# A change to a kernel

A Trainium2 kernel in raw Bass. Each change is traced through the code before it is run; then its result is given, and at the end why.

## The inputs

From the reference program:

~~~python
D_MODEL = 1024
BATCH = 1
SEQ = 256
DEPTH = 1
PLE_DIM = 256
MLA_HEADS = 8
MLA_NOPE_DIM = 64
MLA_ROPE_DIM = 32
MLA_V_DIM = 64
Q_LORA_RANK = 384
KV_LORA_RANK = 256
SB_HEADS = 8
SB_HEAD_DIM = 64
MLA_WIDTH = MLA_HEADS * MLA_V_DIM
SB_WIDTH = SB_HEADS * SB_HEAD_DIM
MIX_WIDTH = MLA_WIDTH + SB_WIDTH
IN_SPLITS = (Q_LORA_RANK,
             Q_LORA_RANK + KV_LORA_RANK,
             Q_LORA_RANK + KV_LORA_RANK + MLA_ROPE_DIM,
             Q_LORA_RANK + KV_LORA_RANK + MLA_ROPE_DIM + SB_WIDTH,
             Q_LORA_RANK + KV_LORA_RANK + MLA_ROPE_DIM + 2 * SB_WIDTH)
IN_COLS = Q_LORA_RANK + KV_LORA_RANK + MLA_ROPE_DIM + 3 * SB_WIDTH
ROPE_THETA = 10000.0
Q_BLOCK = 128
N_EXPERTS = 32
TOP_K = 4
D_FF = 1024
SWIGLU_LIMIT = 7.0
SWIGLU_ALPHA = 1.702
EXPERT_BLOCK = 128
RMS_EPS = 1e-6
MAX_POS_OFFSET = 4096
N_ATTN_HEADS = 8
HEAD_DIM = 64
D_ATTN = N_ATTN_HEADS * HEAD_DIM
MOBA_BLOCK = 256
MOBA_TOPK = 3
Q_CHUNK = 16
N_BUCKETS = 32
MAX_DISTANCE = 128
def setup_inputs(seed=0):
    out = dict(first_inputs(seed))
    for name, value in second_inputs(seed + 1).items():
        if name != "x":
            out[name + "_2"] = value
    return out
def setup_inputs(seed=0):
    import zlib
    import numpy as np
    out = dict(_drawn_inputs(seed))
    spreads = {}
    factors = {'b_gu': 8.0,
     'b_dn': 8.0,
     'g_ple': 6.768,
     'b_r_2': 23.438,
     'b_i_2': 8.0,
     'b_conv_ffn_2': 3.468}
    for name, (base, spread) in spreads.items():
        noise = np.random.default_rng([zlib.crc32(name.encode()), seed]).standard_normal(out[name].shape)
        drawn = base * np.exp(spread * noise) if base else spread * noise
        out[name] = __import__('jax').numpy.asarray(drawn.astype(out[name].dtype))
    for name, factor in factors.items():
        out[name] = (out[name] * factor).astype(out[name].dtype)
    return out
~~~

## The kernel

This version passes the check below. Parts that the changes do not touch are left out, as marked.

~~~python
import math
from contextlib import ExitStack
import numpy as np
import concourse.bass as bass
from concourse import mybir
F32 = mybir.dt.float32
F32R = mybir.dt.float32r
I32 = mybir.dt.int32
U32 = mybir.dt.uint32
ALU = mybir.AluOpType
ACT = mybir.ActivationFunctionType
AX = mybir.AxisListType
P = 128
T = 256
D = 1024
KD = D // P
NE = 32
CAP = 64
NSLOT = 8
SLOTW = 2048
NEG = -1.0e30
EPS = 1e-6
TWO_PI = 2.0 * math.pi
# ... lines 24 to 26 left out
MAGIC = 12582912.0
SBS = 64 ** -0.5
MLS = 96 ** -0.5
MORE = T // CAP - 1
OVX = 17
BDN = 5
EMB = 8
def bucket_table():
    oh = np.zeros((33, 512), np.float32)
    for m in range(512):
        n = 255 - m
        if n < 0:
            oh[32, m] = 1.0
            continue
        b = n if n < 16 else min(31, 16 + int(math.log(n / 16.0) / math.log(128 / 16) * 16 + 1e-9))
        oh[b, m] = 1.0
    return oh
def inv_freq_table():
    f = 10000.0 ** (-np.arange(0, 32, 2, dtype=np.float64) / 32)
    return f.astype(np.float32).reshape(1, 16)
class Events:
    def __init__(self, sem, **groups):
        self.sem, self.base, n = sem, {}, 0
        for name, k in groups.items():
            self.base[name] = n
            n += k
    def __getitem__(self, key):
        name, i = key
        return self.sem, self.base[name] + i + 1
class Steps:
    def __init__(self, sem):
        self.sem, self.n = sem, 0
    def up(self):
        self.n += 1
        return 1
    def now(self):
        return self.sem, self.n
class Banks:
    def __init__(self, full, out):
        self.full, self.out = full, out
        self.uses, self.next = [0] * 8, 0
    def take(self, b=None):
        if b is None:
            b = self.next
            self.next = (b + 1) % 8
        self.uses[b] += 1
        return b, self.uses[b] - 1
    def takes(self, n):
        return [self.take() for _ in range(n)]
    def out_before(self, use):
        return self.out[use[0]], use[1]
    def filled(self, use):
        return self.full[use[0]], use[1] + 1
    def emptied(self, use):
        return self.out[use[0]], use[1] + 1
def build_program(nc, I, out):
    ctx = ExitStack()
    with ctx:
        def sb(name, shape, dt=F32):
            return ctx.enter_context(nc.sbuf_tensor(name, shape, dt))
        def sem(name):
            return ctx.enter_context(nc.semaphore(name))
        def bc(ap, shape):
            return ap.broadcast_to(shape)
# ... lines 91 to 94 left out
        W = sb("W", [P, 2, 2, SLOTW], F32R)
        X = sb("X", [P, 2, KD, T], F32R)
# ... lines 97 to 103 left out
        ps = ctx.enter_context(nc.psum_tensor("ps", [P, 8, 512], F32))
        skew = nc.dram_tensor("skew", [8, 16, 512], F32, kind="Internal").ap()
        def ar(off, *shape):
            n = int(np.prod(shape))
            v = arena[:, off:off + n]
            if len(shape) == 2:
                v = v.rearrange("p (a b) -> p a b", a=shape[0])
            elif len(shape) == 3:
                v = v.rearrange("p (a b c) -> p a b c", a=shape[0], b=shape[1])
            return v
        def halves(buf):
            return (buf[:, 0:1024].rearrange("p (h k) -> p h k", h=8),
                    buf[:, 1024:3072].rearrange("p (h k) -> p h k", h=8))
# ... lines 117 to 129 left out
        SM, Z, L = ar(9216, 3072), ar(12288, 3072), ar(15360, 3072)
# ... lines 131 to 151 left out
        S = [x.bitcast(F32) for x in Sr]
# ... lines 153 to 170 left out
        wgu_o, wdn_o = ring[:, :, :], ring[:, 0:4, :].rearrange("p s (k n) -> p (s k) n", k=2)
        pp, prow2, pT, gfin = ar(0, 2, D), ar(9216, 2, 256), ar(9728, 2, T), ar(5120, 1024)
        Bb, PT3 = ar(0, 3072), ar(0, 3072)
        B0, B1 = halves(Bb)
# ... lines 175 to 185 left out
        av, tv = (uf[:, 1024 * i:1024 * i + 1024].rearrange("p (c t) -> p c t", c=4) for i in range(2))
        o2 = junk[:, 0, :].rearrange("p (t d) -> p t d", t=2)
        fT = ar(0, 22, T)
        tmp = [ar(5632 + 256 * i, T) for i in range(8)]
        rows, used = {}, [0, 0, 0, 0]
        col0 = (0, 88, 176, 264)
        staged = []
        def vec(name, k):
            if name == "g_final":
                return I[name].rearrange("(k p) -> k p", p=P)
            return I[name].rearrange("a (k p) -> (a k) p", p=P)
        def stage_row(tile, name, src, n):
            rows[name] = (tile, used[tile])
            staged.append((tile, stage[used[tile]:used[tile] + n, tile, :], src))
            used[tile] += n
        stage_row(3, "g_attn", vec("g_attn", 8), 8)
        for name, k in (("g_cq", 3), ("g_ckv", 2), ("g_out_mla", 4), ("g_out_sb", 4), ("g_moe", 8),
                        ("g_ple", 8), ("g_pre_mix_2", 8), ("b_conv_lru_2", 4), ("b_r_2", 4), ("b_i_2", 4),
                        ("lam_2", 4), ("g_pre_ffn_2", 8), ("g_final", 8)):
            stage_row(0, name, vec(name, k), k)
        stage_row(0, "w_conv_lru_2", I["w_conv_lru_2"].rearrange("a j (k p) -> (a j k) p", p=P), 16)
        stage_row(1, "w_conv_ffn_2", I["w_conv_ffn_2"][0, 0:2].rearrange("j (k p) -> (j k) p", p=P), 88)
        stage_row(2, "w_conv_ffn_2b", I["w_conv_ffn_2"][0, 2:3].rearrange("j (k p) -> (j k) p", p=P), 44)
        stage_row(2, "b_conv_ffn_2", vec("b_conv_ffn_2", 44), 44)
        n_staged = [sum(t == tile for t, _, _ in staged) for tile in range(4)]
        def col(name, k=0):
            tile, r = rows[name]
            c = col0[tile] + r + k
            return cols[:, c:c + 1]
        places = [ring[:, i, :] for i in range(NSLOT)] + [ar(12288 + 2048 * i, 2048) for i in range(3)] + [ar(0, 2048)]
        loads, count, held = [], [0] * len(places), {}
        turn = {"order": list(range(NSLOT)), "at": 0}
        def take_turns(order):
            turn["order"], turn["at"] = order, 0
        def load(src, n_cols, place=None, **shape):
            i = place
            if place is None:
                i = turn["order"][turn["at"] % len(turn["order"])]
                turn["at"] += 1
            dst = places[i][:, 0:n_cols]
            if shape:
                dst = dst.rearrange("p (a b) -> p a b", **shape)
            count[i] += 1
            loads.append((dst, src, i, held.get(i), count[i]))
            held[i] = len(loads) - 1
            return len(loads) - 1
        def slot(n, a=None):
            v = places[loads[n][2]]
            return v if a is None else v[:, 0:a[0] * a[1]].rearrange("p (a b) -> p a b", a=a[0])
        def kload(src, k0, nk, c0, nc_):
            return load(src[k0 * P:(k0 + nk) * P, c0:c0 + nc_].rearrange("(k p) n -> p k n", p=P), nk * nc_, a=nk)
        def cload(src, c0):
            return load(src[:, c0:c0 + 256].rearrange("(k p) n -> p k n", p=P), 2048, a=KD)
        w_in, w_o = I["w_in"][0], I["w_o"][0]
        L_a = [kload(w_in, k, n, 0, 672) for k, n in ((0, 3), (3, 3), (6, 2))]
        L_qk = [cload(w_in, 672 + 256 * j) for j in range(4)]
        L_v = [kload(w_in, 4 * j, 4, 1696, 512) for j in range(2)]
        L_uq = [kload(I["w_uq"][0], 0, 2, 0, 768), kload(I["w_uq"][0], 2, 1, 0, 768)]
        L_ukv = kload(I["w_ukv"][0], 0, 2, 0, 1024)
        L_o = {j: kload(w_o, 2 * j, 2, 0, 1024) for j in (2, 3, 0, 1)}
        L_gu, L_dn = {}, {}
        def load_gu(x):
            L_gu[x] = [load(I["w_gu"][0, x, k * P:(k + 1) * P, :], 2048, place=11 if (x, k) == (1, 3) else None)
                       for k in range(KD)]
        def load_dn(x):
            L_dn[x] = [kload(I["w_dn"][0, x], 2 * j, 2, 0, 1024) for j in range(4)]
        take_turns([0, 1, 2, 3, 8, 9, 10, 4, 5, 6, 7])
        load_gu(0)
        for x in range(1, NE):
            load_gu(x)
            load_dn(x - 1)
            if x == EMB:
                L_pp = kload(I["w_ple_proj"][0], 0, 2, 0, 1024)
        load_dn(NE - 1)
        first = (turn["at"]) % 11
        take_turns([i for i in turn["order"][first:] + turn["order"][:first] if i < NSLOT])
        L_pg = [kload(I["w_ple_gate"][0], 4 * (j % 2), 4, 512 * (j // 2), 512) for j in range(4)]
        w2 = I["w_in_2"][0]
        L2_xr = [cload(w2, 1536 + 256 * j) for j in range(2)]
        L2_qk = [cload(w2, 256 * j) for j in range(4)]
        L2_gr = [cload(w2, 2048 + 256 * j) for j in range(2)]
        L2_v = [kload(w2, 4 * j, 4, 1024, 512) for j in range(2)]
        L2_o = [kload(I["w_out_2"][0], 2 * j, 2, 0, 1024) for j in (2, 3, 0, 1)]
        wup = I["w_up_2"][0]
        L2_up = [cload(wup, half * 2816 + i * 256) for i in range(11) for half in range(2)]
        L2_dn = [kload(I["w_down_2"][0], 2 * j, 2, 0, 1024) for j in range(11)]
        SPL = (L_a + L_qk + L_v + L_uq + [L_ukv] + [L_o[j] for j in (2, 3, 0, 1)] + L_pg + L2_xr + L2_qk + L2_gr + L2_v + L2_o
               + L2_up + L2_dn)
        order = {n: s for s, n in enumerate(SPL)}
        s_land = [sem(f"s_land{i}") for i in range(len(places))]
        BK = Banks([sem(f"s_full{b}") for b in range(8)], [sem(f"s_out{b}") for b in range(8)])
        full, taken = BK.full, BK.out
        s_stage = [sem(f"s_stage{i}") for i in range(4)]
        (s_x0, s_x1, s_pos, s_inv, s_brt, s_oht, s_rel, s_wr, s_skew, s_bgu, s_bdn, s_p, s_gfin, s_B, s_wbd, s_gmix,
         s_gffn, s_end0, s_end1) = (
            sem("d_" + n) for n in ("x0", "x1", "pos", "inv", "brt", "oht", "rel", "wr", "skew", "bgu", "bdn", "p", "gfin",
                                    "B", "wbd", "gmix", "gffn", "out0", "out1"))
        s_x = [s_x0, s_x1]
        s_scat = sem("s_scattered")
        act_own, dve_own = sem("s_act_own"), sem("s_dve_own")
# ... lines 286 to 303 left out
        s_topd, s_tope = sem("s_top_shifted"), sem("s_top_exps")
        s_gate, s_mk, s_sel = sem("s_gate"), sem("s_mask"), sem("s_sel")
        s_uT = [sem("s_uT_dve"), sem("s_uT_act")]
        s_m1 = sem("s_most")
# ... lines 308 to 310 left out
        s_Ex = sem("s_one_hot")
        s_bhi, s_blo, s_yhi = sem("s_bias_hi"), sem("s_bias_lo"), sem("s_y_hi")
        s_lam = sem("s_lam_log")
        s_set, s_end = sem("s_set"), sem("s_end")
# ... lines 315 to 340 left out
        U_wm = takes(6)
        U_mo = takes(2)
        U_sT = takes(2)
        U_o = [takes(2) for _ in range(2)]
        U_mT = takes(2)
        U_uT = takes(4)
        U_r, U_l = take(), takes(2)
        U_pos = take()
        GB, LB, DB, TB = 4, 5, 6, 7
        U_gath = {(0, i): take(i) for i in range(4)}
        U_up, U_dn, U_turn, U_pT, U_gs = {}, {}, {}, {}, {}
        U_y, used_at = None, {}
        def plan_place(i):
            U_pT[i], U_gs[i] = take(TB), take(DB)
        def plan_down(x):
            U_dn[x] = take(DB)
        n_used = 0
        for x in range(NE):
# ... lines 359 to 364 left out
            if x == BDN:
                U_gT = take(TB)
            U_up[x] = (take(GB), take(LB))
            for k in range(KD):
                n_used += k < KD - 1
                used_at[L_gu[x][k]] = (s_used, n_used) if k < KD - 1 else BK.filled(U_up[x][1])
            if x == 0:
                continue
            plan_down(x - 1)
            for j in range(4):
                n_used += j < 3
                used_at[L_dn[x - 1][j]] = (s_used, n_used) if j < 3 else BK.filled(U_dn[x - 1])
            if x == 1:
                U_y = [[take(0), take(1)], [take(2), take(3)]]
# ... lines 379 to 390 left out
        for j in range(4):
            n_used += j < 3
            used_at[L_dn[NE - 1][j]] = (s_used, n_used) if j < 3 else BK.filled(U_dn[NE - 1])
        BK.next = 4
        U_hT = takes(4)
# ... lines 396 to 424 left out
        for s in range(56):
            if s in ends:
                pair_free[s] = BK.filled(ends[s])
            else:
                n_pair += 1
                pair_free[s] = (s_pair, n_pair)
        pair_free[15] = BK.filled(U_y[1][1])
        pair_free.update({56 + j: (s_fused, 2 * j + 2) for j in range(11)})
        def unloaded(n):
            if n in order:
                return s_lo, order[n] + 1
            return BK.filled(U_pp[1][1]) if n == L_pp else used_at[n]
        def halved(s):
            n, b = SPL[s], s % 2
            w = loads[n][0]
            m = w.shape[1]
            return [W[:, b, j, 0:m * w.shape[2]].rearrange("p (a b) -> p a b", a=m) for j in range(2)]
        def whole(use, n=512):
            return ps[:, use[0], 0:n]
        def in_two(use):
            return ps[:, use[0], :].rearrange("p (a b) -> p a b", a=2)
        def in_four(use):
            return ps[:, use[0], :].rearrange("p (a b) -> p a b", a=4)
        def h_o(t, n):
            return BK.emptied(U_o[t][n])
        def h_moe(t, n):
            return BK.emptied(U_y[t][n])
        parity = [4 * (hd % 2) + hd // 2 for hd in range(8)]
        block = ctx.enter_context(nc.Block())
        @block.sync
        def _(e):
            xv = I["x"][0].rearrange("(t p) d -> p t d", p=P)
            for t in range(2):
                e.dma_start(h[:, t, :], xv[:, t, :]).then_inc(s_x[t], 16)
            e.dma_start(staged[0][1], staged[0][2]).then_inc(s_stage[3], 16)
            for n, (dst, src, i, before, _) in enumerate(loads):
                if n == L_gu[OVX + 1][0]:
                    e.wait_ge(s_over, 1)
                    most = e.value_load(over, min_val=0, max_val=T - 1)
                    with e.If(most >= CAP):
                        e.wait_ge(*BK.filled(U_dn[OVX - 1]))
                        e.wait_ge(s_set, 1 + 2 * MORE)
                        with e.Fori(0, MORE * NE) as r:
                            e.dma_start(wgu_o, I["w_gu"][0, bass.ds(r % NE, 1), :, :].rearrange(
                                "a (k p) n -> p (a k) n", p=P)).then_inc(o_d, 16)
                            e.dma_start(bgo[0:1, :], I["b_gu"][0, bass.ds(r % NE, 1), :]).then_inc(o_d, 16)
                            e.wait_ge(o_p, r * 6 + 3)
                            e.dma_start(wdn_o, I["w_dn"][0, bass.ds(r % NE, 1), :, :].rearrange(
                                "a (k p) n -> p (a k) n", p=P)).then_inc(o_d, 16)
                            e.wait_ge(o_p, r * 6 + 6)
                            e.sem_inc(s_end, 1)
                if before is not None:
                    e.wait_ge(*unloaded(before))
                elif i >= NSLOT:
                    e.wait_ge(*BK.filled(U_so[1]))
                e.dma_start(dst, src).then_inc(s_land[i], 16)
            o = out[0].rearrange("(t p) d -> p t d", p=P)
            for t in range(2):
                for n in range(2):
                    c = slice(n * 512, (n + 1) * 512)
                    e.wait_ge(*BK.emptied(U_dd[t][n]))
                    e.dma_start(o[:, t, c], h[:, t, c]).then_inc((s_end0, s_end1)[t], 16)
            e.wait_ge(s_end0, 32)
            e.wait_ge(s_end1, 32)
        @block.gpsimd
        def _(e):
            e.memset(ident[:, :], 0.0).then_inc(pool.sem, 1)
            e.wait_ge(*pool["zero", 0])
            e.affine_select(out=ident[:, :], in_=ident[:, :], compare_op=ALU.not_equal, fill=1.0, base=0,
                            pattern=[[-1, P]], channel_multiplier=1).then_inc(pool.sem, 1)
            e.memset(msk[:, 0:2, :], 0.0).then_inc(pool.sem, 1)
            e.memset(msk[:, 2, :], -1.0).then_inc(pool.sem, 1)
            e.wait_ge(*pool["mzero", 1])
            for m, (op, fill) in enumerate(((ALU.is_ge, NEG), (ALU.is_gt, NEG), (ALU.is_gt, 0.0))):
                e.affine_select(out=msk[:, m, :], in_=msk[:, m, :], compare_op=op, fill=fill, base=P, pattern=[[-1, T]],
                                channel_multiplier=1).then_inc(pool.sem, 1)
            e.iota(iota, [[1, CAP]], base=0, channel_multiplier=0,
                   allow_small_or_imprecise_dtypes=True).then_inc(pool.sem, 1)
            e.memset(onec, 1.0).then_inc(pool.sem, 1)
            for tile, dst, src in staged[1:]:
                if tile == 0:
                    e.dma_start(dst, src).then_inc(s_stage[0], 16)
            for t in range(2):
                e.dma_start(posi[:, t:t + 1],
# ... lines 509 to 516 left out
            e.dma_start(rel[0:32, :], I["rel_bias_2"]).then_inc(s_rel, 16)
            e.dma_start(wr[:, :, :], I["w_router"][0].rearrange("(k p) e -> p k e", p=P)).then_inc(s_wr, 16)
            e.wait_ge(*BK.emptied(U_rb))
            e.dma_start(skew, bc(R8.unsqueeze(1), [8, 16, 512])).then_inc(s_skew, 16)
            e.wait_ge(*BK.filled(U_mo[1]))
            for c in range(2):
                for part in range(2):
                    q = 64 * c + 32 * part
                    e.dma_start(braw[q:q + 32].rearrange("e (g n) -> e g n", g=2),
                                I["b_gu"][0].rearrange("e (g c n) -> e c g n", g=2, c=2)[:, c]).then_inc(s_bgu, 16)
            e.wait_ge(*h_o(1, 1))
            e.memset(tri, 1.0).then_inc(pool.sem, 1)
            e.wait_ge(*pool["tri", 0])
            e.affine_select(out=tri, in_=tri, compare_op=ALU.is_ge, fill=0.0, base=0, pattern=[[1, P]],
                            channel_multiplier=-1).then_inc(pool.sem, 1)
            e.iota(i32, [[1, NE]], base=0, channel_multiplier=0,
                   allow_small_or_imprecise_dtypes=True).then_inc(pool.sem, 1)
            e.memset(stk, 0.0).then_inc(pool.sem, 1)
            for q in range(4):
                e.wait_ge(*pool["stk", q])
                e.affine_select(out=stk, in_=stk, compare_op=ALU.not_equal, fill=1.0, base=-32 * q, pattern=[[-1, NE]],
                                channel_multiplier=1).then_inc(pool.sem, 1)
            e.memset(Eoh, 0.0).then_inc(pool.sem, 1)
            e.wait_ge(*pool["ez", 0])
            for part in range(2):
                if part:
                    e.wait_ge(*pool["eoh", 0])
                e.affine_select(out=Eoh, in_=Eoh, compare_op=ALU.not_equal, fill=1.0, base=-32 * part,
                                pattern=[[-64, 2], [-1, NE]], channel_multiplier=1).then_inc(pool.sem, 1)
            e.dma_start(bdn[0:NE, :], I["b_dn"][0]).then_inc(s_bdn, 16)
            e.wait_ge(s_gate, 1)
            e.dma_start(prow2, I["p"][0, 0].rearrange("(t p) d -> p t d", p=P)).then_inc(s_p, 16)
            e.wait_ge(*pool["eoh", 1])
            for x in range(NE):
                if x >= 2:
                    e.wait_ge(*BK.filled(U_up[x - 2][1]))
                e.tensor_copy(Ex[x % 2].rearrange("p (c s) -> p c s", c=2),
                              bc(Eoh[:, :, x:x + 1], [P, 2, CAP])).then_inc(s_Ex, 1)
            e.wait_ge(*BK.filled(U_up[NE - 1][1]))
            e.dma_start(gfin, bc(I["g_final"].rearrange("(a d) -> a d", a=1), [P, D])).then_inc(s_gfin, 16)
            e.memset(ar(3072, 1024), 0.0).then_inc(pool.sem, 1)
            e.wait_ge(*pool["wz", 0])
            for i, n in enumerate(("w_r_2", "w_i_2")):
                v = I[n][0].rearrange("(j s) c d -> s c j d", s=2)
                for s2 in range(2):
                    e.dma_start(wbd[i][64 * s2:64 * s2 + 64, :, 64 * s2:64 * s2 + 64], v[s2]).then_inc(s_wbd, 16)
            e.wait_ge(s_gfin, 16)
            for n in range(2):
                c = slice(n * 512, (n + 1) * 512)
                for t in range(2):
                    e.wait_ge(*hsum["ple", 2 * n + t])
                    e.tensor_tensor(u[:, t, c], h[:, t, c], gfin[:, c], ALU.mult).then_inc(s_y, 1)
            e.wait_ge(s_skew, 16)
            for a in range(8):
                q = slice(16 * a, 16 * a + 16)
                e.dma_start(B0[q], bass.AP(skew.tensor, 255 - 16 * a, [[511, 16], [8192, 8], [1, P]])).then_inc(s_B, 16)
                e.dma_start(B1[q], bass.AP(skew.tensor, 127 - 16 * a, [[511, 16], [8192, 8], [1, T]])).then_inc(s_B, 16)
            e.dma_start(gmix, bc(I["g_post_mix_2"], [P, D])).then_inc(s_gmix, 16)
            e.dma_start(gffn, bc(I["g_post_ffn_2"], [P, D])).then_inc(s_gffn, 16)
            for x in U_gr[2:4]:
                e.wait_ge(*BK.emptied(x))
            e.wait_ge(s_xc, 4)
            e.tensor_tensor(ig, ig, xc, ALU.mult).then_inc(lru.sem, 1)
            e.wait_ge(s_decay, 1)
            e.wait_ge(s_tanh, 1)
            e.tensor_tensor(rg, av, av, ALU.mult).then_inc(lru.sem, 1)
            e.wait_ge(s_root2, 1)
            e.wait_ge(*lru["ix", 0])
            e.tensor_tensor(ig, ig, tv, ALU.mult).then_inc(lru.sem, 1)
        @block.scalar
        def _(e):
            own = Steps(act_own)
            primed = [300]
            def prime(f):
                e.activation(sm[:, primed[0]:primed[0] + 1], onec, f)
                primed[0] += 1
            def split(s):
                n = SPL[s]
                if s >= 2:
                    e.wait_ge(*pair_free[s - 2])
                e.wait_ge(s_land[loads[n][2]], 16 * loads[n][4])
                e.activation(halved(s)[0], loads[n][0], ACT.Copy).then_inc(s_hi, 1)
            def parts(stage_, uses, hi, nk, gain):
                for k in range(0, nk, 2):
                    b = uses[k // 2][0]
                    e.wait_ge(*BK.filled(uses[k // 2]))
                    for j in range(min(2, nk - k)):
                        x = e.activation(hi[:, k + j, :], ps[:, b, j * T:(j + 1) * T], ACT.Copy, scale=gain(k + j))
                    x.then_inc(x_hi.sem, 1)
            def root(name, i, c, n):
                e.wait_ge(*means[name, i])
                e.activation(rs[:, c:c + n], rs[:, c:c + n], ACT.Sqrt).then_inc(roots.sem, 1)
# ... lines 609 to 657 left out
            for x in U_c:
                e.wait_ge(*BK.emptied(x))
            parts("c", U_cT, xin[0], 5, lambda k: col("g_cq", k) if k < 3 else col("g_ckv", k - 3))
            split(10)
            for t in range(2):
# ... lines 663 to 704 left out
            for t in range(2):
                e.wait_ge(*BK.emptied(U_mo[t]))
                e.activation(junk_a[:, t, :], mlh[:, t, :], ACT.Square, accum_out=ss[:, t:t + 1]).then_inc(squares.sem, 1)
            root("mla", 0, 0, 2)
# ... lines 709 to 723 left out
            prime(ACT.Exp)
            e.wait_ge(*BK.filled(U_r))
            e.activation(lgq, whole(U_r, T), ACT.Copy).then_inc(taken[U_r[0]], 1)
            e.wait_ge(s_topd, 1)
            e.activation(e8, e8, ACT.Exp).then_inc(s_tope, 1)
            def gather(j, i):
                x = U_gath[j, i]
                if j >= 2:
                    e.wait_ge(*BK.filled(U_up[4 * j - 5][1]))
                e.wait_ge(*BK.filled(x))
                for a in range(2):
                    y = e.activation(xg[j % 2][:, 2 * i + a, :], ps[:, x[0], a * 256:(a + 1) * 256], ACT.Copy,
                                     scale=col("g_moe", 2 * i + a))
                y.then_inc(taken[x[0]], 1)
            def turn(x):
                if x >= 2:
                    e.wait_ge(*BK.filled(U_dn[x - 2]))
                e.wait_ge(*BK.filled(U_turn[x]))
                e.activation(actT[x % 2], ps[:, TB, :].rearrange("p (j m) -> p j m", j=4),
                             ACT.Copy).then_inc(taken[TB], 1)
            def gates(x):
                e.wait_ge(s_glu, x + 1)
                e.activation(sig, glu, ACT.Sigmoid, scale=1.702).then_inc(s_sig, 1)
            def place(i):
                e.wait_ge(*BK.filled(U_pT[i]))
                if i >= 2:
                    e.wait_ge(s_scat, 2 * i - 2)
                e.activation(GTr[i % 2], in_two(U_pT[i]), ACT.Copy).then_inc(taken[TB], 1)
            def down(x):
                e.wait_ge(*BK.filled(U_dn[x]))
                if x >= 2:
                    e.wait_ge(s_scat, x - 1)
                e.wait_ge(*BK.emptied(U_gs[x // 2]))
                e.activation(yhi[x % 2], ps[:, DB, :], ACT.Copy, scale=gs[:, x:x + 1]).then_inc(s_yhi, 1)
# ... lines 758 to 774 left out
            for x in range(1, NE):
                if x == 1 or x % 2 == 0:
                    place(x // 2)
                if x == 1:
                    turn(0)
# ... lines 780 to 817 left out
            def gate_half(n):
                for t in range(2):
                    e.wait_ge(*BK.filled(U_pg[t][n]))
                    e.activation(u[:, t, n * 512:(n + 1) * 512], whole(U_pg[t][n]), ACT.Sigmoid,
                                 scale=rs[:, t:t + 1]).then_inc(taken[U_pg[t][n][0]], 1)
# ... lines 823 to 863 left out
            def exps(c):
                e.wait_ge(shift2, 1 + c // 8)
                st = (T0, T1)[c // 8][:, c % 8, :]
                e.activation(st, st, ACT.Exp, bias=mx[:, c:c + 1], accum_out=rsum[:, c:c + 1]).then_inc(exps2, 1)
# ... lines 868 to 898 left out
            def square_rows(t, uses):
                for n in range(2):
                    e.wait_ge(*BK.filled(uses[t][n]))
                    e.activation(junk[:, t, n * 512:(n + 1) * 512], whole(uses[t][n]), ACT.Square,
                                 accum_out=ss[:, 2 * t + n:2 * t + n + 1]).then_inc(squares.sem, 1)
            def square_h(t):
                for n in range(2):
                    e.wait_ge(*BK.emptied(U_mix[t][n]))
                e.activation(u[:, t, :], h[:, t, :], ACT.Square, accum_out=ss[:, t:t + 1]).then_inc(squares.sem, 1)
# ... lines 908 to 928 left out
            def inner(k):
                e.wait_ge(s_f, k + 1)
                if k < 7:
                    e.wait_ge(s_xfree, k + 1)
                elif k == 7:
                    e.wait_ge(*BK.filled(U_cv[43]))
                else:
                    e.wait_ge(s_fused, k - 7)
                e.activation(X[:, 0, k % 8, :], fT[:, k, :], ACT.Copy).then_inc(s_fhi, 1)
# ... lines 938 to 967 left out
        def _(e):
            own = Steps(dve_own)
            def step(x):
                x.then_inc(own.sem, own.up())
            def split(s):
                hi, lo = halved(s)
                e.wait_ge(s_hi, s + 1)
                e.tensor_tensor(lo, loads[SPL[s]][0], hi.bitcast(F32), ALU.subtract).then_inc(s_lo, 1)
            def parts(stage_, uses, hi, lo, nk, gain):
                for k in range(0, nk, 2):
                    b = uses[k // 2][0]
                    e.wait_ge(*x_hi[stage_, k // 2])
                    for j in range(min(2, nk - k)):
                        x = e.scalar_tensor_tensor(out=lo[:, k + j, :], in0=ps[:, b, j * T:(j + 1) * T], scalar=gain(k + j),
                                                   in1=hi[:, k + j, :].bitcast(F32), op0=ALU.mult, op1=ALU.subtract)
                    x.then_inc(taken[b], 1)
            def mean(c, n, wait, name=None):
                e.wait_ge(*wait)
                x = e.tensor_scalar(rs[:, c:c + 1], ss[:, c:c + 1], 1.0 / n, EPS, ALU.mult, ALU.add)
                if name:
                    x.then_inc(means.sem, 1)
            def over_root(name, i, c, n):
                e.wait_ge(*roots[name, i])
                step(e.reciprocal(rs[:, c:c + n], rs[:, c:c + n]))
                e.wait_ge(*own.now())
            def columns_in(tile, use, event):
                e.wait_ge(*BK.filled(use))
                n = used[tile]
                e.tensor_copy(cols[:, col0[tile]:col0[tile] + n], whole(use, n)).then_inc(taken[use[0]], 1)
# ... lines 997 to 1012 left out
            for i in range(4):
# ... lines 1014 to 1037 left out
                if i == 1:
                    for c, n in enumerate((384, 384, 256, 256)):
                        mean(c, n, squares["c", c], "c" if c == 3 else None)
                    over_root("c", 0, 0, 4)
                    for a, b_ in ((0, 384), (384, 640)):
# ... lines 1043 to 1046 left out
            def rope(x1, x2, c, s_, tmp1, tmp2, last=None):
# ... lines 1048 to 1055 left out
                if last is None:
                    step(x)
                else:
                    x.then_inc(last, 1)
            for t in range(2):
# ... lines 1061 to 1083 left out
            def stick_sums(i):
                z, l_, lh, n = ((Z[:, 0:1024], L[:, 0:1024], L0, P), (Z[:, 1024:3072], L[:, 1024:3072], L1, T))[i]
                e.wait_ge(logs, i + 1)
                step(e.scalar_tensor_tensor(out=l_, in0=z, scalar=0.0, in1=l_, op0=ALU.max, op1=ALU.add))
                e.wait_ge(*own.now())
                for hd in range(8):
                    r = lh[:, hd, ::-1]
                    step(e.tensor_tensor_scan(r, bc(onec, [P, n]), r, 0.0, ALU.mult, ALU.subtract))
                e.wait_ge(*own.now())
                e.tensor_tensor(l_, l_, z, ALU.add).then_inc(sticks, 1)
            stick_sums(0)
            split(9)
            parts("c", U_cT, *xin, 5, lambda k: col("g_cq", k) if k < 3 else col("g_ckv", k - 3))
            split(10)
            stick_sums(1)
# ... lines 1099 to 1151 left out
            for t in range(2):
                e.wait_ge(*BK.filled(U_mo[t]))
                e.tensor_tensor(mlh[:, t].rearrange("p (h d) -> p h d", h=8),
                                ps[:, U_mo[t][0], :].rearrange("p (h d) -> p h d", h=8),
                                bc(rsum[:, 8 * t:8 * t + 8].unsqueeze(2), [P, 8, 64]), ALU.mult).then_inc(taken[U_mo[t][0]], 1)
            mean(0, 512, squares["mla", 0])
            mean(1, 512, squares["mla", 1], "mla")
# ... lines 1159 to 1166 left out
            for q in (32, 96):
                b = bgu2[q:q + 32]
                e.tensor_tensor(b, braw[q:q + 32], b.bitcast(F32), ALU.subtract).then_inc(s_blo, 1)
            for t in range(2):
                for n in range(2):
# ... lines 1172 to 1213 left out
            e.wait_ge(*own.now())
            e.tensor_reduce(gate, oh.rearrange("p t j e -> p t e j"), AX.X, ALU.add).then_inc(s_gate, 1)
            e.wait_ge(s_mk, 1)
            e.wait_ge(*BK.filled(U_pos))
# ... lines 1218 to 1223 left out
            def select(j):
                c = slice(4 * j, 4 * j + 4)
                if j >= 2:
                    e.wait_ge(*BK.filled(U_gath[j - 2, 3]))
                e.tensor_tensor(Sr[j % 2], bc(iota.unsqueeze(1).unsqueeze(1), [P, 2, 4, CAP]),
                                bc(posm[:, :, c].unsqueeze(3), [P, 2, 4, CAP]), ALU.is_equal).then_inc(s_sel, 1)
            def gates(x):
                gb, lb = U_up[x]
                if x:
                    e.wait_ge(s_actv, x)
# ... lines 1234 to 1245 left out
            def rows_of(i):
                c = slice(2 * (i % 2), 2 * (i % 2) + 2)
                if i:
                    e.wait_ge(*BK.filled(U_gs[i - 1]))
                if i % 2 == 0:
                    e.wait_ge(s_sel, i // 2 + 1)
                for t in range(2):
                    x = e.tensor_copy(Sg[:, t], bc(S[i // 2 % 2][:, t, c, :].unsqueeze(2), [P, 2, 2, CAP]))
                x.then_inc(s_Sg, 1)
            def gates_of(i):
                e.wait_ge(*BK.filled(U_gs[i]))
                e.tensor_copy(gs[:, 2 * i:2 * i + 2], ps[:, DB, 0:2]).then_inc(taken[DB], 1)
            def down(x):
                e.wait_ge(s_yhi, x + 1)
                e.scalar_tensor_tensor(out=ylo[x % 2], in0=ps[:, DB, :], scalar=gs[:, x:x + 1], in1=yhi[x % 2].bitcast(F32), op0=ALU.mult,
                                       op1=ALU.subtract).then_inc(taken[DB], 1)
# ... lines 1262 to 1292 left out
            def gathered(a):
                c = col0[0] + rows["g_moe"][1]
                for i in range(2):
                    x = U_gath[0, 2 * a + i]
                    e.wait_ge(*BK.filled(x))
                    e.tensor_tensor(xg[0][:, 4 * i:4 * i + 4, P * a:P * a + P], in_four(x),
                                    bc(cols[:, c + 4 * i:c + 4 * i + 4].unsqueeze(2), [P, 4, P]),
                                    ALU.mult).then_inc(taken[x[0]], 1)
# ... lines 1301 to 1354 left out
            def gate_half(n):
                c = slice(n * 512, (n + 1) * 512)
                for t in range(2):
                    e.wait_ge(*BK.emptied(U_pg[t][n]))
                    step(e.tensor_tensor(u[:, t, c], u[:, t, c], pp[:, t, c], ALU.mult))
                    e.wait_ge(*own.now())
                    e.tensor_tensor(h[:, t, c], h[:, t, c], u[:, t, c], ALU.add).then_inc(hsum.sem, 1)
# ... lines 1362 to 1390 left out
            def scaled(dst, i, use, done):
                e.wait_ge(*BK.filled(use))
                e.tensor_tensor(dst[:, 2 * i:2 * i + 2, :], in_two(use), bc(rsb.unsqueeze(1), [P, 2, T]),
                                ALU.mult).then_inc(done, 1)
# ... lines 1395 to 1402 left out
            def conv(c):
                e.wait_ge(*BK.emptied(U_xr[min(c, 2)]))
                step(e.tensor_scalar(xc[:, c, :], xr[:, c, :], col("w_conv_lru_2", 12 + c), col("b_conv_lru_2", c), ALU.mult,
                                     ALU.add))
                for d in (1, 2, 3):
                    e.wait_ge(*own.now())
                    x = e.scalar_tensor_tensor(out=xc[:, c, d:], in0=xr[:, c, 0:T - d], scalar=col("w_conv_lru_2", (3 - d) * 4 + c),
                                               in1=xc[:, c, d:], op0=ALU.mult, op1=ALU.add)
                    if d < 3:
                        step(x)
                x.then_inc(s_xc, 1)
# ... lines 1414 to 1455 left out
            def gelu_in(i):
                e.wait_ge(*BK.filled(U_gg[i]))
                for j in range(2):
                    y = e.tensor_tensor(gr[:, 2 * i + j, :], ps[:, U_gg[i][0], j * T:(j + 1) * T], rsb, ALU.mult)
                y.then_inc(taken[U_gg[i][0]], 1)
# ... lines 1461 to 1495 left out
            def gained(name, t, n, uses, gb):
                c = slice(n * 512, (n + 1) * 512)
                e.wait_ge(*squares[name, 2 * t + n])
                step(e.tensor_tensor(u[:, t, c], whole(uses[t][n]), gb[:, c], ALU.mult))
            def mean_rows(name, t, uses, gb):
                r = rs[:, t:t + 1]
                gained(name, t, 0, uses, gb)
                e.wait_ge(*squares[name, 2 * t + 1])
                step(e.tensor_tensor(r, ss[:, 2 * t:2 * t + 1], ss[:, 2 * t + 1:2 * t + 2], ALU.add))
                e.wait_ge(*own.now())
                e.tensor_scalar(r, r, 1.0 / D, EPS, ALU.mult, ALU.add).then_inc(means.sem, 1)
                gained(name, t, 1, uses, gb)
            def add_rows(t, n, uses):
                x = uses[t][n]
                c = slice(n * 512, (n + 1) * 512)
                e.scalar_tensor_tensor(out=h[:, t, c], in0=u[:, t, c], scalar=rs[:, t:t + 1], in1=h[:, t, c], op0=ALU.mult,
                                       op1=ALU.add).then_inc(taken[x[0]], 1)
            def mean_h(t):
                e.wait_ge(*squares["ffn", t])
                e.tensor_scalar(rs[:, 2 + t:3 + t], ss[:, t:t + 1], 1.0 / D, EPS, ALU.mult, ALU.add).then_inc(means.sem, 1)
# ... lines 1516 to 1543 left out
            def inner(k):
                e.wait_ge(s_fhi, k + 1)
                e.tensor_tensor(X[:, 1, k % 8, :], fT[:, k, :], X[:, 0, k % 8, :].bitcast(F32),
                                ALU.subtract).then_inc(s_flo, 1)
# ... lines 1548 to 1582 left out
        def _(e):
            def claim(use):
                if use[1]:
                    e.wait_ge(*BK.out_before(use))
            def mm3(o, x, w, start, stop, wide):
                pairs = ((x[0], w[0]), (x[0], w[1]), (x[1], w[0])) if wide else ((w[0], x[0]), (w[0], x[1]), (w[1], x[0]))
                for i, (l, r) in enumerate(pairs):
                    y = e.matmul(o, l, r, start=start and i == 0, stop=stop and i == 2)
                return y
            def turned(use, src, k, m):
                claim(use)
                b = use[0]
                for j in range(m):
                    for t in range(2):
                        y = e.transpose(ps[:, b, j * T + t * P:j * T + (t + 1) * P], src[:, t, (k + j) * P:(k + j + 1) * P],
                                        ident[:, :])
                y.then_inc(full[b], 1)
            def rows_in(s, ks, kk0, uses, x, k_first, k_last, width, n_cols, x_ready=None, by_tile=False):
                hi, lo = halved(s)
                e.wait_ge(s_lo, s + 1)
                turns = [(i, k, t) for t in range(2) for i, k in enumerate(ks)] if by_tile else [
                    (i, k, t) for i, k in enumerate(ks) for t in range(2)]
                for i, k, t in turns:
# ... lines 1606 to 1616 left out
            def columns_in(s, m, ap, ks=range(KD), x_ready=None):
                hi, lo = halved(s)
                c = slice(m * P, (m + 1) * P)
                for k in ks:
                    if x_ready:
                        for token in x_ready(k):
                            e.wait_ge(*token)
                    y = mm3(ap, [z[:, k, :] for z in xin], (hi[:, k, c], lo[:, k, c]), k == 0, k == KD - 1, False)
                return y
            def two_columns(s, use):
                e.wait_ge(s_lo, s + 1)
                claim(use)
                for m in range(2):
                    y = columns_in(s, m, ps[:, use[0], m * T:(m + 1) * T])
                y.then_inc(full[use[0]], 1)
# ... lines 1632 to 1730 left out
            def weigh_columns(s0, s1, order_, uses, ready):
                blocks = [(hd, s0[:, hd, :]) for hd in order_]
                for hd in order_:
                    blocks += [(8 + hd, s1[:, hd, 0:P]), (8 + hd, s1[:, hd, P:T])]
                for g, x in enumerate(uses):
                    claim(x)
                    for j in range(4):
                        c, src = blocks[4 * g + j]
                        e.wait_ge(*ready(c))
                        y = e.transpose(ps[:, x[0], j * P:(j + 1) * P], src, ident[:, :])
                    y.then_inc(full[x[0]], 1)
# ... lines 1742 to 1763 left out
            for x in U_ukv[0] + U_ukv[1]:
                e.wait_ge(*BK.emptied(x))
            weigh_values(PT, vm, U_mo, U_wm)
            e.wait_ge(*normed["sb", 0])
            for i in range(2):
# ... lines 1769 to 1780 left out
            for t in range(2):
                e.wait_ge(*h_o(t, 1))
                for k in range(KD):
                    y = e.transpose(ps[:, U_uT[k // 2][0], (k % 2) * T + t * P:(k % 2) * T + (t + 1) * P],
                                    h[:, t, k * P:(k + 1) * P], ident[:, :])
                    if t and k % 2:
                        y.then_inc(full[U_uT[k // 2][0]], 1)
            claim(U_r)
            e.wait_ge(s_wr, 16)
            for k in range(KD):
                q = slice(32 * (k % 4), 32 * (k % 4) + 32)
                if k % 2 == 0:
                    e.wait_ge(*BK.emptied(U_uT[k // 2]))
                y = e.matmul(ps[q, U_r[0], 0:T], wr[:, k, :], uTp[:, k, :], start=k < 4, stop=k >= 4)
            y.then_inc(full[U_r[0]], 1)
            e.wait_ge(*BK.emptied(U_r))
            e.wait_ge(*pool["stk", 4])
            for t in range(2):
# ... lines 1799 to 1808 left out
            def gather_two(a):
                for i in range(2):
                    x = U_gath[0, 2 * a + i]
                    claim(x)
                    e.wait_ge(s_sel, 1)
                    for q in range(4):
                        k = 4 * i + q
                        for t in range(2):
                            y = e.matmul(ps[:, x[0], q * P:(q + 1) * P], u[:, t, k * P:(k + 1) * P],
                                         S[0][:, t, 2 * a:2 * a + 2], start=t == 0, stop=t == 1)
                    y.then_inc(full[x[0]], 1)
            def gather(j, i):
                x = U_gath[j, i]
                claim(x)
                e.wait_ge(s_sel, j + 1)
                for a in range(2):
                    k = 2 * i + a
                    for t in range(2):
                        y = e.matmul(ps[:, x[0], a * 256:(a + 1) * 256], u[:, t, k * P:(k + 1) * P], S[j % 2][:, t],
                                     start=t == 0, stop=t == 1)
                y.then_inc(full[x[0]], 1)
            def bias(x):
                e.wait_ge(s_Ex, x + 1)
                for half, use in enumerate(U_up[x]):
                    claim(use)
                    e.matmul(ps[:, use[0], :], Ex[x % 2], bgu2[:, half * 512:half * 512 + 512],
                             start=True, stop=False)
            def up(x):
                xs, c0 = xg[(x // 4) % 2], (x % 4) * CAP
                if x:
                    bias(x)
                    for i in (range(4) if x >= 4 else (2, 3) if x >= 2 else ()):
                        e.wait_ge(*BK.emptied(U_gath[x // 4, i]))
                for k in range(KD):
                    if x == 0 and k % 4 == 0:
                        e.wait_ge(*BK.emptied(U_gath[0, k // 4]))
                    if x == 1 and k == 2:
                        place(0)
                    if x == 1 and k == 5:
                        turn(0)
                    if x in (2, 3) and k == 4:
                        gather(1, 2 * x - 4)
                    if x == BDN and k == 4:
# ... lines 1852 to 1854 left out
                        y.then_inc(full[TB], 1)
                    n = L_gu[x][k]
                    w = slot(n)
                    e.wait_ge(s_land[loads[n][2]], 16 * loads[n][4])
                    for half, use in enumerate(U_up[x]):
                        for c in range(2):
                            y = e.matmul(ps[c * 64:c * 64 + 64, use[0], :], xs[:, k, c0:c0 + CAP],
# ... lines 1862 to 1866 left out
            def turn(x):
                claim(U_turn[x])
                e.wait_ge(s_actv, x + 1)
                for j in range(4):
                    y = e.transpose(ps[:, TB, j * P:(j + 1) * P], actv[:, j * P:(j + 1) * P], ident[:, :])
                y.then_inc(full[TB], 1)
            def place(i):
                claim(U_pT[i])
                e.wait_ge(s_Sg, i + 1)
# ... lines 1876 to 1886 left out
            def down(x):
                claim(U_dn[x])
                e.wait_ge(*BK.emptied(U_turn[x]))
                for kk in range(KD):
# ... lines 1891 to 1898 left out
                    if kk == KD - 1:
                        y.then_inc(full[DB], 1)
                    elif kk % 2:
                        y.then_inc(s_used, 1)
            def scatter(x):
                e.wait_ge(*BK.emptied(U_dn[x]))
                e.wait_ge(*BK.emptied(U_pT[x // 2]))
                turns = [(t, c) for t in range(2) for c in range(2)] if x < NE - 1 else [(t, c) for c in range(2) for t in range(2)]
                for t, c in turns:
                    b, q = U_y[t][c][0], slice(c * 64, c * 64 + 64)
# ... lines 1909 to 1918 left out
            def more_rounds():
                with e.If(most >= CAP):
                    e.wait_ge(*BK.emptied(U_turn[OVX]))
                    e.wait_ge(s_set, 1 + 2 * MORE)
                    with e.Fori(0, MORE * NE) as r:
# ... lines 1924 to 1959 left out
                        y.then_inc(o_p, 1)
            e.wait_ge(s_blo, 2)
            bias(0)
            gather_two(0)
            up(0)
            for x in range(1, NE):
                if x % 2 == 0:
                    place(x // 2)
                up(x)
                down(x - 1)
# ... lines 1970 to 1991 left out
                if x == EMB - 1:
                    claim(U_pp0)
                    e.wait_ge(s_p, 16)
                    for k in range(2):
                        for t in range(2):
                            y = e.transpose(ps[:, TB, k * T + t * P:k * T + (t + 1) * P], prow2[:, t, k * P:(k + 1) * P],
                                            ident[:, :])
                    y.then_inc(full[TB], 1)
# ... lines 2000 to 2065 left out
            weigh_values(PT3, v2, U_o2, U_w2)
            mix_ready = lambda k: BK.emptied(U_aT[k // 2]) if k < 4 else (s_lrul, k - 3)
            rows_in(30, (4, 5), 0, U_mix, xin, 4, 3, 512, 1024, mix_ready).then_inc(s_pair, 1)
            rows_in(31, (6, 7), 0, U_mix, xin, 4, 3, 512, 1024, mix_ready).then_inc(s_pair, 1)
# ... lines 2070 to 2092 left out
            for i in range(22):
                e.wait_ge(s_lo, 35 + i)
                for m in range(2):
                    x = U_cv[2 * i + m]
                    claim(x)
                    if i == 21 and m:
# ... lines 2099 to 2101 left out
                        continue
                    columns_in(34 + i, m, whole(x, T), x_ready=fT_ready if i + m == 0 else None).then_inc(full[x[0]], 1)
            turns = [(k, t) for k in range(20) for t in range(2)] + [(k, t) for t in range(2) for k in (20, 21)]
            for k, t in turns:
# ... lines 2106 to 2121 left out
_INS = ['x', 'p', 'positions', 'w_in', 'g_attn', 'g_cq', 'w_uq', 'g_ckv', 'w_ukv', 'g_out_mla', 'g_out_sb', 'w_o', 'g_moe',
# ... lines 2123 to 2126 left out
def kernel(**inputs):
# ... lines 2128 to 2134 left out
    for name, a in given.items():
        arrays[f"in_{name}_dram"] = a
        aps[name] = nc.dram_tensor(f"in_{name}_dram", a.shape, mybir.dt.from_np(a.dtype), kind="ExternalInput").ap()
    out = nc.dram_tensor("out_0_dram", (1, T, D), F32, kind="ExternalOutput").ap()
# ... lines 2139 to 2142 left out
~~~

## The check

Each version is built for the chip and then run in the instruction-level simulator with its race detector on. The run must end, and the outputs must be finite and agree with the reference within bounds. A version can fail by a data race, a semaphore race, a deadlock, NaN or inf, wrong values, a read of memory that it has not written, or a refusal by the build. The simulator fills memory that was never written with NaN and refuses most reads of bytes that still belong to an earlier tile.

## Change 1, to the kernel above

~~~diff
--- before.py
+++ after.py
@@ -213,6 +213,7 @@
             c = col0[tile] + r + k
             return cols[:, c:c + 1]
         places = [ring[:, i, :] for i in range(NSLOT)] + [ar(12288 + 2048 * i, 2048) for i in range(3)] + [ar(0, 2048)]
+        places += [ar(4096, 2048), ar(6144, 2048), ar(8192, 2048)]
         loads, count, held = [], [0] * len(places), {}
         turn = {"order": list(range(NSLOT)), "at": 0}
         def take_turns(order):
@@ -244,15 +245,24 @@
         L_ukv = kload(I["w_ukv"][0], 0, 2, 0, 1024)
         L_o = {j: kload(w_o, 2 * j, 2, 0, 1024) for j in (2, 3, 0, 1)}
         L_gu, L_dn = {}, {}
-        def load_gu(x):
-            L_gu[x] = [load(I["w_gu"][0, x, k * P:(k + 1) * P, :], 2048, place=11 if (x, k) == (1, 3) else None)
-                       for k in range(KD)]
+        def load_gu(x, k, place=None):
+            L_gu.setdefault(x, {})[k] = load(I["w_gu"][0, x, k * P:(k + 1) * P, :], 2048, place=place)
         def load_dn(x):
             L_dn[x] = [kload(I["w_dn"][0, x], 2 * j, 2, 0, 1024) for j in range(4)]
         take_turns([0, 1, 2, 3, 8, 9, 10, 4, 5, 6, 7])
-        load_gu(0)
+        for k in range(6):
+            load_gu(0, k)
+        load_gu(1, 0)
+        load_gu(1, 1, place=11)
+        load_gu(0, 6, place=13)
+        for k in range(2, 6):
+            load_gu(1, k)
+        load_gu(1, 6, place=12)
+        load_gu(0, 7, place=14)
+        load_gu(1, 7)
         for x in range(1, NE):
-            load_gu(x)
+            for k in range(KD if x > 1 else 0):
+                load_gu(x, k)
             load_dn(x - 1)
             if x == EMB:
                 L_pp = kload(I["w_ple_proj"][0], 0, 2, 0, 1024)
@@ -475,6 +485,12 @@
                             e.sem_inc(s_end, 1)
                 if before is not None:
                     e.wait_ge(*unloaded(before))
+                elif i == 12:
+                    e.wait_ge(s_blo, 2)
+                elif i == 13:
+                    e.wait_ge(*BK.filled(U_mo[1]))
+                elif i == 14:
+                    e.wait_ge(*BK.filled(U_r))
                 elif i >= NSLOT:
                     e.wait_ge(*BK.filled(U_so[1]))
                 e.dma_start(dst, src).then_inc(s_land[i], 16)
@@ -544,7 +560,7 @@
                 e.affine_select(out=Eoh, in_=Eoh, compare_op=ALU.not_equal, fill=1.0, base=-32 * part,
                                 pattern=[[-64, 2], [-1, NE]], channel_multiplier=1).then_inc(pool.sem, 1)
             e.dma_start(bdn[0:NE, :], I["b_dn"][0]).then_inc(s_bdn, 16)
-            e.wait_ge(s_gate, 1)
+            e.wait_ge(*BK.filled(U_up[0][1]))
             e.dma_start(prow2, I["p"][0, 0].rearrange("(t p) d -> p t d", p=P)).then_inc(s_p, 16)
             e.wait_ge(*pool["eoh", 1])
             for x in range(NE):
~~~

### Trace

1. The diff, hunk by hunk.
- `places += [...]` adds three places of 2048 columns: 12 is arena 4096..6144, 13 is 6144..8192, 14 is 8192..10240. `count` and `s_land` grow with `len(places)` to 15.
- `load_gu(x, k, place)` now issues one chunk. The first 16 chunks of experts 0 and 1 are listed in a new order, with places 11, 12, 13 and 14 used once each. `L_gu[x]` becomes a dict keyed by k.
- Sync queue: the first loads into 12, 13 and 14 wait on `s_blo` 2, `BK.filled(U_mo[1])` and `BK.filled(U_r)`.
- Pool queue: the wait before the `prow2` DMA changes from `s_gate` 1 to `BK.filled(U_up[0][1])`.

2. Slot turns under the order 0,1,2,3,8,9,10,4,5,6,7. Chunks (0,0)..(0,5) take 0,1,2,3,8,9. (1,0) takes 10 and (1,1) takes 11. (0,6) takes 13. (1,2)..(1,5) take 4,5,6,7. (1,6) takes 12 and (0,7) takes 14. (1,7) takes turn 11, which is slot 0 again. There are 12 turns for these chunks, where the earlier code used 15. `load_dn(0)` then starts at slot 1, and expert 2 at slot 9.

3. Does the new order break a landing count? `count[i]` rises in issue order and every user waits `16 * loads[n][4]` on its own place. Slot 0's second MoE load, (1,7), has `before` equal to `L_gu[0][0]`. Its token is `used_at` = `(s_used, 1 + earlier)`, met by `up(0)` at k = 0. The DMA that overwrites slot 0 therefore waits for the matmul that read it. A middle trip, (2,0) into slot 9, waits for `L_gu[0][5]`, also read in `up(0)`. The counts close.

4. Is the dict safe for the other readers? `L_gu[x][k]` is indexed by `k in range(KD)` in the plan and in `up`. `L_gu[OVX + 1][0]` is chunk (18,0). For x > 1 the loop runs k = 0..7 in order, so (18,0) is still the first chunk of its expert. The tail rotation `first = turn["at"] % 11` is computed from the new total, and each later load takes its predecessor from `held`. This closes.

5. Sync order: (0,6) waits on `U_mo[1]`, (1,2)..(1,5) wait on the `s_lo` of earlier ring holders, (1,6) waits on `s_blo` 2, (0,7) waits on `U_r`. `s_blo` is raised by DVE from `braw`, which pool loads after `U_mo[1]`. That pool DMA stands before pool's new wait, so `s_blo` does not depend on it. `U_r` is filled by the router matmuls, which need `h`, `wr` and `uTp`, none of which comes from a MoE load. No cycle is visible in the sync queue itself.

6. Which other bytes share the new places? `gfin` is 5120..6144, inside place 12; its DMA waits `BK.filled(U_up[NE - 1][1])`, long after `up(1)` read (1,6). `prow2` is 9216..9728 and `pT` is 9728..10240, both inside place 14. (0,7) must therefore be read before `prow2` lands; the changed pool wait supplies exactly that order, since `U_up[0][1]` is filled by the last chunk of `up(0)`. `SM` is 9216..12288. The remaining tenants of 4096..10240 (`braw` and `uTp` among them) are declared in left-out lines, so whether `U_r`, `U_mo[1]` and `s_blo` release all of them cannot be judged.

7. The new pool wait needs its neighbours. In program order pool now runs:
- `e.wait_ge(*BK.filled(U_up[0][1]))`
- the `prow2` DMA
- `e.wait_ge(*pool["eoh", 1])`
- the loop whose x = 0 trip is `e.tensor_copy(Ex[x % 2]..., ...).then_inc(s_Ex, 1)`

So the first increment of `s_Ex` comes only after `full[5]` (LB = 5) has reached the value of use `U_up[0][1]`.

8. Who fills `U_up[0][1]`? `filled(use)` is `full[5] >= use[1] + 1`. Each claimed use of a bank gets one `then_inc(full[b], 1)`, so earlier users of bank 5 bring it only to `use[1]`. The missing increment belongs to `up(0)`: its k-loop writes `ps[..., use[0], :]` for both uses. The exact increment line is among those left out, but `used_at` takes `BK.filled(U_up[x][1])` as the token of chunk k = 7, so it marks that chunk's read.

9. What does PE do before `up(0)`? The printed order is `e.wait_ge(s_blo, 2)`, `bias(0)`, `gather_two(0)`, `up(0)`. `bias(0)` opens with `e.wait_ge(s_Ex, x + 1)`, that is `s_Ex >= 1`. Its own matmuls have `start=True, stop=False` and no increment. PE's stream therefore stops at `s_Ex >= 1` before any matmul of `up(0)`.

10. Can `s_Ex` reach 1 otherwise? The only printed increment is pool's `tensor_copy`. Could left-out lines on another engine raise it? The thresholds `x + 1` match the 32 pool increments one for one, so a further increment would break the meaning of every later wait. Can a later `full[5]` increment release pool? All of them stand behind `bias(0)` on PE. The old wait had no such loop: `s_gate` is raised by DVE after the top-k, which does not need `Ex`.

11. The cycle is therefore: pool waits for `full[5]` from `up(0)`; PE waits in `bias(0)` for `s_Ex` 1; `s_Ex` 1 stands behind pool's wait. The Trainium skill page on debugging hangs names an unsatisfiable set of semaphore waits as a usual cause. Each engine has its own instruction stream, and neither can pass its wait.

12. Remaining places. Later `Ex` trips use `if x >= 2: wait BK.filled(U_up[x - 2][1])`, a lag of two experts and consistent with two buffers; the new wait applies a lag of zero to x = 0. ACT, DVE and sync would drain up to their first need of `up(0)` and stop too: sync waits at (1,7) on `s_used`, DVE in `gates(0)`.

13. Weighing. The wait cycle of steps 7 to 11 holds on every schedule and is met at the start of the MoE phase. A race over the early reuse of arena 6144..10240 is only possible, since some of its tenants are left out. The forecast is a hang with PE at `s_Ex >= 1` and pool at `full[5]`.

Verdict before the run: it deadlocks (chance of passing: 2 in 100).

### Result

The version deadlocked.

~~~text
DeadlockException: Deadlock detected!
simulate(): machine quiescent with 13 timeline(s) still parked — deadlock:
  Core 0: PE waits for PL, PL waits for PE.
  The program has branches, so an instruction said to be still to come may never run.
  Core 0: PE is stuck at I-5156 (EventSemaphore, just before kernel.py:1850): s_one_hot (Sem195) is 0 and must be >= 1. PL I-1096 (TensorCopy, kernel.py:569) would add 1, but comes 1 instruction after I-1094, where PL is stuck; 31 more instructions would add to it.
  Core 0: PL is stuck at I-1094 (DMACopy, kernel.py:564): s_full5 (Sem120) is 10 and must be >= 11. PE I-5221 (Matmult, kernel.py:1877) would add 1, but comes 54 instructions after I-5156, where PE is stuck
~~~

## Trying a fix

Steps 7 to 11 found this fault. PL I-1094 is the `prow2` DMA, held until `s_full5` goes from 10 to 11; PE I-5221 adds that, 54 instructions after PE I-5156, `bias(0)` waiting for `s_one_hot` 1. A repair must start the first `Ex` copies before `up(0)`, yet land `prow2` after it.

~~~diff
--- before.py
+++ after.py
@@ -561,10 +561,11 @@
                                 pattern=[[-64, 2], [-1, NE]], channel_multiplier=1).then_inc(pool.sem, 1)
             e.dma_start(bdn[0:NE, :], I["b_dn"][0]).then_inc(s_bdn, 16)
-            e.wait_ge(*BK.filled(U_up[0][1]))
-            e.dma_start(prow2, I["p"][0, 0].rearrange("(t p) d -> p t d", p=P)).then_inc(s_p, 16)
+            e.wait_ge(s_gate, 1)
             e.wait_ge(*pool["eoh", 1])
             for x in range(NE):
                 if x >= 2:
                     e.wait_ge(*BK.filled(U_up[x - 2][1]))
+                if x == 2:
+                    e.dma_start(prow2, I["p"][0, 0].rearrange("(t p) d -> p t d", p=P)).then_inc(s_p, 16)
                 e.tensor_copy(Ex[x % 2].rearrange("p (c s) -> p c s", c=2),
                               bc(Eoh[:, :, x:x + 1], [P, 2, CAP])).then_inc(s_Ex, 1)
~~~

Trips 0 and 1 of `Ex` again need only `s_gate` and `eoh`, so `bias(0)` and `up(0)` can run. Trip 2 already waits for `U_up[0][1]`, which orders `prow2` after the read of chunk (0,7); PE first needs `s_p` at x = 7. Restoring `s_gate` keeps the old order before `Ex`. The remaining risk is a hidden race between places 11 to 14 and tenants declared in left-out lines, though the run reached the MoE phase without reporting one. Chance of passing: 85 in 100.

The patched version passed the check.

The pass confirms that the wait cycle is gone and no other fault hid behind it in the simulator; the patched version was not run on a chip. The patch cures the fault and gives up none of the new places: `prow2` only follows two `Ex` copies. Keeping `s_gate` before `Ex` guards against tenants in left-out lines, a guess; no run shows that this wait is needed.

## Why change 1 failed

The deciding rule comes from the code: on an in-order queue, a wait may not stand before an increment on which the producer of the awaited event depends. Before the change Pool waited there on `s_gate` 1, which DVE raises after the top-k, without `Ex`. The Trainium skill's hang-debugging page lists unsatisfiable semaphore waits as a cause of kernel hangs, so a chip would hang too (not run).

The trace in hindsight. The forecast before the run was right, and steps 7 to 11 decided it. Step 12 is false in "DVE in `gates(0)`". `gathered` on DVE waits for `U_gath[0, ...]`, filled by `gather_two(0)`, which is behind `bias(0)`, and `up(0)` waits for those banks to be emptied. So DVE stops in `gathered`, before `gates(0)`; its call site is left out and the message does not name DVE's stop. Step 8 rested on a left-out increment, which the message confirms. Step 6 is false where it places all the remaining tenants of 4096..10240 in left-out lines: the printed `fT = ar(0, 22, T)` covers 0..5632 and the eight `tmp` buffers cover 5632..7680. Neither bears on the deadlock. Step 6 left open the early reuse of the arena; the patched version keeps those places and passed, which settles it for the simulator only.

To carry over. When a wait on an in-order queue is moved to a later event, list every increment that stands behind it on that queue and check whether the producer of the awaited event needs one of them first.
